# A change to a kernel

A Trainium2 kernel in raw Bass. Each change is traced through the code before it is run; then its result is given, and at the end why.

## The inputs

From the reference program:

~~~python
D_MODEL = 2048
BATCH = 1
SEQ = 256
DEPTH = 1
POOL_WIDTH = D_MODEL // 2
POOL_WINDOWS = (2, 4, 8, 16)
POOL_GROUPS = len(POOL_WINDOWS)
POOL_GROUP_DIM = POOL_WIDTH // POOL_GROUPS
SB_HEAD_DIM = 128
SB_HEADS = (D_MODEL // 2) // SB_HEAD_DIM
SB_WIDTH = SB_HEADS * SB_HEAD_DIM
N_BRANCHES = 2
IN_WIDTH = POOL_WIDTH + 3 * SB_WIDTH + N_BRANCHES * D_MODEL
D_FF = 4 * D_MODEL
Q_BLOCK = 128
N_MOD = 6
EPS = 1e-6
ATTN_WIDTH = D_MODEL // 2
ATTN_HEAD_DIM = 128
ATTN_HEADS = ATTN_WIDTH // ATTN_HEAD_DIM
DILATED_BRANCHES = ((128, 1), (512, 4), (2048, 16))
ROPE_THETA = 500000.0
ROPE_DIM = ATTN_HEAD_DIM // 4
HG_WIDTH = D_MODEL - ATTN_WIDTH
HG_EXPAND = 128
HG_HEADS = HG_WIDTH // HG_EXPAND
HG_CHUNK = 64
MIX_WIDTH = ATTN_WIDTH + HG_WIDTH
IN_COLS = 3 * ATTN_WIDTH + 4 * HG_WIDTH
D_FF_2 = 4 * D_MODEL
_drawn_inputs = setup_inputs
def setup_inputs(seed=0):
    out = dict(first_inputs(seed))
    for name, value in second_inputs(seed + 1).items():
        if name != "x":
            out[name + "_2"] = value
    return out
def setup_inputs(seed=0):
    import zlib
    import numpy as np
    out = dict(_drawn_inputs(seed))
    spreads = {}
    factors = {'norm1_w': 5.295,
     'q_norm_w': 8.0,
     'k_norm_w': 8.0,
     'pool_scale': 3.775,
     'norm1_w_2': 4.807,
     'q_norm_w_2': 8.0,
     'k_norm_w_2': 8.0,
     'attn_out_norm_w_2': 36.458,
     'hg_lb_logits_2': 8.0,
     'hg_norm_w_2': 8.0,
     'norm2_w_2': 11.031,
     'norm2_w': 3.852}
    for name, (base, spread) in spreads.items():
        noise = np.random.default_rng([zlib.crc32(name.encode()), seed]).standard_normal(out[name].shape)
        drawn = base * np.exp(spread * noise) if base else spread * noise
        out[name] = __import__('jax').numpy.asarray(drawn.astype(out[name].dtype))
    for name, factor in factors.items():
        out[name] = (out[name] * factor).astype(out[name].dtype)
    return out
~~~

## The kernel

This version passes the check below. Parts that the changes do not touch are left out, as marked.

~~~python
from contextlib import ExitStack
import numpy as np
import concourse.bass as bass
from concourse import mybir
F32 = mybir.dt.float32
F32R = mybir.dt.float32r
I32 = mybir.dt.int32
ALU = mybir.AluOpType
ACT = mybir.ActivationFunctionType
AX = mybir.AxisListType.X
D = 2048
S = 256
KT = D // 128
EPS = 1e-6
# ... lines 15 to 22 left out
class Op:
    def __init__(self, eng, sem=None, value=0):
        self.eng, self.sem, self.value, self.used = eng, sem, value, False
class Queues:
# ... lines 27 to 30 left out
    def put(self, eng, fn, waits):
        op = Op(eng, self.sems[eng])
        for w in waits:
            w.used = True
        self.q[eng].append((waits, fn, op))
        return op
    def pe(self, fn, *waits):
        return self.put("pe", fn, waits)
    def act(self, fn, *waits):
        return self.put("act", fn, waits)
    def dve(self, fn, *waits):
        return self.put("dve", fn, waits)
    def pool(self, fn, *waits):
        return self.put("pool", fn, waits)
    def dma(self, eng, sem, out, in_, *waits):
        n = self.counts[id(sem)] = self.counts.get(id(sem), 0) + 16
        op = Op("dma", sem, n)
        for w in waits:
            w.used = True
        self.q[eng].append((waits, lambda e: e.dma_start(out, in_), op))
# ... lines 51 to 58 left out
    def play(self, name, e):
        seen = {}
        for waits, fn, op in self.q[name]:
            need = {}
            for w in waits:
# ... lines 64 to 76 left out
def constants():
    i = np.arange(128)
    s, t = i[:, None], i[None, :]
    sq = {
# ... lines 81 to 91 left out
    for w in (2, 4, 8, 16):
        src, dst = p[:, None], p[None, :]
# ... lines 94 to 119 left out
def two_pi_parts(scale):
    import math
    left = [math.pi * 2 * scale]
    parts = []
    rest = 2 * math.pi
    for bits in (9, 9, 9):
# ... lines 126 to 128 left out
        parts.append(v * scale)
        rest -= v
    parts.append(float(np.float32(rest)) * scale)
    return parts
def program(nc, I, C, out):
    ctx = ExitStack()
    with ctx:
        Q = Queues(nc, ctx)
        pe, act, dve, pool = Q.pe, Q.act, Q.dve, Q.pool
        def sb(name, shape, dt=F32, stack=ctx):
            return stack.enter_context(nc.sbuf_tensor(name, shape, dt))
        def sem(name):
            return ctx.enter_context(nc.semaphore(name))
        PS = ctx.enter_context(nc.psum_tensor("PS", [128, 8, 512], F32))
        RAW = sb("RAW", [128, NR, 1024])
        WH = sb("WH", [128, NH, 1024], F32R)
        WL = sb("WL", [128, NH, 1024], F32R)
        AH = sb("AH", [128, KT, S], F32R)
        AL = sb("AL", [128, KT, S], F32R)
        X = sb("X", [128, 2, D])
        ACC = sb("ACC", [128, D])
        G = sb("G", [128, D])
        SQ = sb("SQ", [128, 2 * 128])
        VC = sb("VC", [128, 112])
# ... lines 153 to 162 stand in the diff
        misc = {}
        def load(name, dst, src, *waits):
            if name not in misc:
                misc[name] = sem("s_" + name)
            return Q.dma("pool", misc[name], dst, src, *waits)
        def mm(o, l, r, start, stop, *waits):
            return pe(lambda e: e.matmul(o, l, r, start=start, stop=stop, skip_group_check=True), *waits)
        def tr(o, i, *waits):
            return pe(lambda e: e.transpose(o, i, ident), *waits)
        def tt(o, a, b, op, *waits):
            return dve(lambda e: e.tensor_tensor(o, a, b, op), *waits)
        def ts(o, a, s1, s2, op0, op1, *waits):
            if s2 is None:
                return dve(lambda e: e.tensor_scalar(o, a, s1, None, op0), *waits)
            return dve(lambda e: e.tensor_scalar(o, a, s1, s2, op0, op1), *waits)
        def stt(o, a, s, b, op0, op1, *waits):
            return dve(lambda e: e.scalar_tensor_tensor(out=o, in0=a, scalar=s, in1=b, op0=op0, op1=op1), *waits)
        def af(o, i, f, *waits, **kw):
            return act(lambda e: e.activation(o, i, f, **kw), *waits)
        def red(o, i, op, *waits):
            return dve(lambda e: e.tensor_reduce(o, i, AX, op), *waits)
        f32 = lambda ap: ap.bitcast(F32)
        plan = []
        def plan_w(name, w, k0, nk, n0):
            for k in range(k0, k0 + nk, 2):
                src = w[k * 128:(k + 2) * 128, n0:n0 + 512].rearrange("(t p) n -> p t n", p=128)
                plan.append(("w", name, src))
        def ada_chunks(w, g, blk):
            v = w.rearrange("(p t) n -> p t n", t=16)
            return [("a", (blk, g, t, h), v[:, t, g * D + h * 1024:g * D + (h + 1) * 1024])
                    for t in range(16) for h in range(2)]
        def spread(part, groups, a, b):
            todo = [c for g in groups for c in g + [None] * 6][:-6]
            n, mixed, done = b - a, list(part[:a]), 0
            for i, item in enumerate(part[a:b]):
                mixed.append(item)
                while done * n < (i + 1) * len(todo):
                    if todo[done] is not None:
                        mixed.append(todo[done])
                    done += 1
            return mixed + list(part[b:])
# ... lines 204 to 218 left out
        ada1 = [ada_chunks(I["w_ada"][0], g, 0) for g in range(6)]
        ada2 = [ada_chunks(I["w_ada_2"][0], g, 1) for g in range(6)]
        seg_in1(range(0, 16))
        for n in range(4):
            plan_w("aup", I["w_a_up"][0], 0, 8, n * 512)
        for n in range(4):
            plan_w("bup", I["w_b_up"][0], 0, 8, n * 512)
        for n in range(4):
            plan_w("wo", I["w_o"][0], 0, 16, n * 512)
        head_plan, plan = plan, []
# ... lines 229 to 232 left out
        for n in range(4):
            plan_w("out2", I["w_out_2"][0], 8, 8, n * 512)
        for n in range(4):
            plan_w("out2", I["w_out_2"][0], 0, 8, n * 512)
        in2_plan, plan = plan, []
# ... lines 238 to 244 stand in the diff
        raw_rel = [[] for _ in range(NR)]
        w_rel = [[] for _ in range(NH)]
        state = {"emit": 0, "w": 0, "got": 0}
# ... lines 248 to 254 left out
        def emit_next():
            j = state["emit"]
            state["emit"] += 1
            kind, info, src = plan[j]
            slot = j % NR
            flat = RAW[:, slot, :]
            if kind == "w":
                d = Q.dma("sp", raw_sem[slot], flat.rearrange("p (t n) -> p t n", t=2), src, *raw_rel[slot])
                b = state["w"] % NH
                state["w"] += 1
                hi = af(WH[:, b, :], flat, ACT.Copy, d, *w_rel[b])
                lo = tt(WL[:, b, :], flat, f32(WH[:, b, :]), ALU.subtract, hi, d, *w_rel[b])
                raw_rel[slot] = [hi, lo]
                conv.append((info, b, hi, lo))
                return True
            d = Q.dma("sp", raw_sem[slot], flat, src, *raw_rel[slot])
# ... lines 271 to 341 left out
        for name, n in rows:
            src = I[name][0].rearrange("(r c) -> r c", c=128)
# ... lines 344 to 350 left out
        def vc(name, t=0):
            return VC[:, vcol[name] + t:vcol[name] + t + 1]
# ... lines 353 to 364 left out
        def load_gate(blk, g):
            src = I["b_ada" if blk == 0 else "b_ada_2"][0:1, g * D:(g + 1) * D].partition_broadcast(128)
# ... lines 367 to 380 left out
        def finish_ada(blk, g, ops):
# ... lines 382 to 389 left out
            dst = 4 * blk + {0: 1, 1: 0, 3: 3, 4: 2}[g]
# ... lines 391 to 412 left out
        def linear(name, nk, hi, lo, ready, evac, k0=0, late=False):
            b = 2 * (pair[0] % 2)
            pair[0] += 1
            for k in range(0, nk, 2):
                _, s, h, l = get(name)
                for kk in range(2):
                    kt = k0 + k + kk
                    wh = WH[:, s, kk * 512:(kk + 1) * 512]
                    wl = WL[:, s, kk * 512:(kk + 1) * 512]
                    for t in range(2):
                        o = PS[:, b + t, :]
                        first, last = k + kk == 0, k + kk == nk - 1
                        ah, al = hi[:, kt, t * 128:(t + 1) * 128], lo[:, kt, t * 128:(t + 1) * 128]
                        w = [h, l, *ready[kt]] + (bank_rel[b + t] if first else [])
                        mm(o, ah, wh, first, False, *w)
                        mm(o, ah, wl, False, False)
                        m = mm(o, al, wh, False, last)
                w_rel[s] = [m]
                if k + 2 < nk:
                    after_chunk()
            finish_block(b, evac, m, late)
        def linear_t(name, hi, lo, ready, evac):
            b = 2 * (pair[0] % 2)
            pair[0] += 1
            for k in range(0, KT, 2):
                _, s, h, l = get(name)
                for kk in range(2):
                    kt = k + kk
                    first, last = kt == 0, kt == KT - 1
                    for j in range(4):
# ... lines 443 to 445 left out
                        w = [h, l, *ready[kt]] + (bank_rel[b + j // 2] if first else [])
                        mm(o, wh, hi[:, kt, :], first and j % 2 == 0, False, *w)
                        mm(o, wh, lo[:, kt, :], False, False)
                        m = mm(o, wl, hi[:, kt, :], False, last)
                w_rel[s] = [m]
# ... lines 451 to 470 stand in the diff
                    cols = slice(n * 512, (n + 1) * 512)
                    sc = SS[:, 10 + t:11 + t]
                    if t == 0:
                        ops[t, n] = ts(xn[:, t, cols], X[:, t, cols], sc, None, ALU.mult, None, r)
                    else:
                        ops[t, n] = af(xn[:, t, cols], X[:, t, cols], ACT.Copy, r, scale=sc)
            return ops
        def normed_t(mod, hi, lo, xn, h, x_ops, dst_rel, ready):
# ... lines 479 to 484 stand in the diff
                    o = PS[:, bk, (k % 2) * 256:(k % 2) * 256 + 256]
                    for t in range(2):
                        w = bank_rel[bk] if k % 2 == 0 and t == 0 else []
                        m = tr(o[:, t * 128:(t + 1) * 128], xn[:, t, k * 128:(k + 1) * 128], xs[t, k // 4], lq, *w)
                vs = []
                for k in (k2, k2 + 1):
                    o = PS[:, bk, (k % 2) * 256:(k % 2) * 256 + 256]
                    vs.append(ts(h[:, k % 4, :], o, a_col[:, k:k + 1], b_col[:, k:k + 1], ALU.mult, ALU.add,
# ... lines 493 to 503 stand in the diff
            try:
                next(gen)
                side.append(gen)
# ... lines 507 to 513 left out
        def split_from_psum(ps, hi, lo, scale, *waits):
            if scale is None:
                c = af(hi, ps, ACT.Copy, *waits)
                l = tt(lo, ps, f32(hi), ALU.subtract, c)
            else:
                c = af(hi, ps, ACT.Copy, *waits, scale=scale)
                l = stt(lo, ps, scale, f32(hi), ALU.mult, ALU.subtract, c)
# ... lines 521 to 525 left out
        def squares(dump, t, n, *waits):
            return af(dump, X[:, t, n * 512:(n + 1) * 512], ACT.Square, *waits, accum_out=SS[:, 4 * t + n:4 * t + n + 1])
        def squares_later(ops, rel, dump, t, n, x):
            def emit():
                ops[t, n] = squares(dump, t, n, x)
                rel[t] = [ops[t, n]]
# ... lines 532 to 538 left out
        def ff(name, hi, lo, ready, fa, fb, store):
# ... lines 540 to 545 left out
            f_ready = [None] * 16
            f_rel = [[], []]
            rel = [[], []]
# ... lines 549 to 551 left out
            def first(r):
                half = r % 2
                for cb in range(2):
                    def evac(j, ps, m, cb=cb):
                        base = 8 * half + 4 * cb + 2 * j
                        a = af(rl[:, j, :], ps, ACT.Relu, m, *rel[j])
                        hh = fa[:, base:base + 2, :].rearrange("p a b -> p (a b)")
                        ll = fb[:, base:base + 2, :].rearrange("p a b -> p (a b)")
                        c = af(hh, rl[:, j, :], ACT.Square, a, *f_rel[half])
                        s = af(fs[:, j, :], rl[:, j, :], ACT.Square, a, *rel[j])
                        l = tt(ll, fs[:, j, :], f32(hh), ALU.subtract, s, c, *f_rel[half])
                        rel[j] = [l, c]
                        f_ready[base] = f_ready[base + 1] = [c, l]
                        return [a]
                    linear_t(name + "1", hi, lo, ready, evac)
            def second(r):
                half = r % 2
                for n in range(4):
                    cols = slice(n * 512, (n + 1) * 512)
                    def evac(t, ps, m, n=n, cols=cols):
                        f_rel[half] = [m]
                        a = acc[:, t, cols]
                        if r == 0:
                            acc_op[t, n] = af(a, ps, ACT.Copy, m)
                            return [acc_op[t, n]]
                        v = tt(a, ps, a, ALU.add, m, acc_op[t, n])
                        acc_op[t, n] = v
                        if r < 7:
                            return [v]
                        p = tt(tmp[:, t, :], a, G[:, cols], ALU.mult, v, *g_now, *trel[t])
                        x = tt(X[:, t, cols], X[:, t, cols], tmp[:, t, :], ALU.add, p)
                        trel[t] = [x]
                        xout[t, n] = x
                        if not store:
                            squares_later(xout, trel, tmp[:, t, :], t, n, x)
                        if store:
                            Q.dma("pool", s_out, out[0, t * 128:(t + 1) * 128, cols], X[:, t, cols], x)
# ... lines 589 to 595 stand in the diff
                    first(r + 1)
                second(r)
# ... lines 598 to 606 stand in the diff
                r = split_from_psum(PS[:, bk, 0:256], hi[:, k, :], lo[:, k, :],
                                    None if scale is None else scale(k), m, *dst_rel)
                bank_rel[bk] = r
                ready[k] = r
                if (k + 1) % per == 0:
                    yield
        phase.close()
        at_ = ExitStack()
        BH = sb("BH", [128, KT, S], F32R, at_)
        BL = sb("BL", [128, KT, S], F32R, at_)
        UQ = sb("UQ", [128, 4, 2, 1024], F32, at_)
        SG = sb("SG", [128, 2, D], F32, at_)
        TMP = sb("TMP", [128, 2, 512], F32, at_)
        ST = sb("ST", [128, 512], F32, at_)
# ... lines 621 to 627 stand in the diff
            bk = 4 + (k2 // 2) % 3
            for k in (k2, k2 + 1):
                for t in range(2):
                    m = tr(PS[:, bk, (k % 2) * 256 + t * 128:(k % 2) * 256 + t * 128 + 128],
                           xn[:, t, k * 128:(k + 1) * 128], xs[t], lq, *(bank_rel[bk] if k == k2 and t == 0 else []))
            c = af(xT[:, k2:k2 + 2, :].rearrange("p a s -> p (a s)"), PS[:, bk, :], ACT.Copy, m)
            bank_rel[bk] = [c]
# ... lines 635 to 640 left out
        a_ready, vs = [], []
        for k in range(KT + 2):
            if k < KT:
                v = ts(xT[:, k, :], xT[:, k, :], a_col[:, k:k + 1], b_col[:, k:k + 1], ALU.mult, ALU.add,
                       xt_ops[k // 2], *mods)
                vs.append((v, af(AH[:, k, :], xT[:, k, :], ACT.Copy, v)))
            if k >= 2:
                v, c = vs[k - 2]
                l = tt(AL[:, k - 2, :], xT[:, k - 2, :], f32(AH[:, k - 2, :]), ALU.subtract, c)
                a_ready.append([c, l])
        last_norm = [a_ready[-1][1], *a_ready[-2]]
        PM = SG[:, 0, 0:1536]
# ... lines 653 to 662 left out
        def proj1(n):
            which, half = n // 2, n % 2
            def evac(t, ps, m):
                dst = UQ[:, which, t, half * 512:(half + 1) * 512]
                a = af(dst, ps, ACT.Copy, m, *last_norm, *(pool_done if which == 3 else []))
                u_ops[which, t, half] = a
                if which not in (1, 2):
                    return [a]
                s = af(TMP[:, t, :], ps, ACT.Square, m, *last_norm, *tmp_rel[t])
                r = red(MS[:, which - 1, t, half * 4:half * 4 + 4], heads(TMP[:, t, :]), ALU.add, s)
                tmp_rel[t] = [r]
                q_ms[which, t, half] = r
                return [s]
            linear("in1", 16, AH, AL, a_ready, evac, late=True)
        b_ready = [None] * 16
        def pooling():
            for g in range(4):
                for c in range(2):
                    o = PS[:, 4, c * 256:c * 256 + 256]
                    m0, m1 = PM[:, g * 384:g * 384 + 256], PM[:, g * 384 + 256:g * 384 + 384]
# ... lines 683 to 723 left out
        QKT = UQ[:, 0, 0, :].rearrange("p (b x) -> p b x", b=2)
# ... lines 725 to 728 left out
        def stick(h):
            b = h % 2
            qk, e1, e2, e3 = QKT[:, b, :], E1[:, b, :], E2[:, b, :], E3[:, b, :]
            T, Z, E, O = PS[:, 4, :], PS[:, 5, :], PS[:, 6, :], PS[:, 7, :]
# ... lines 733 to 769 left out
            b_ready[8 + h] = split_from_psum(O[:, 0:256], BH[:, 8 + h, :], BL[:, 8 + h, :], None, m)
            bank_rel[7] = b_ready[8 + h]
# ... lines 772 to 783 left out
                    except StopIteration:
                        gens.remove(g)
                yield
# ... lines 787 to 837 stand in the diff
        b1 = ExitStack()
        BH = sb("BH1", [128, KT, S], F32R, b1)
        BL = sb("BL1", [128, KT, S], F32R, b1)
        pn = ExitStack()
        h2 = [None] * KT
        xn = sb("xn1", [128, 2, D], F32, pn)
        hn = sb("hn1", [128, 4, 256], F32, pn)
        start(normed_t(1, BH, BL, xn, hn, [[xw[t, n] for n in range(4)] for t in range(2)], [a_last[0], *b_last, *m_ready[15]], h2))
        x_ops = ff("ff", BH, BL, h2, AH, AL, False)
# ... lines 847 to 861 left out
        POS = sb("POS", [128, 2], I32, b2)
# ... lines 863 to 872 left out
        a_ready = [None] * KT
# ... lines 874 to 899 left out
        def in2(n):
            if n < 6:
                which, half = n // 2, n % 2
                def evac(t, ps, m):
                    a = af(QK[:, which, t, half * 512:(half + 1) * 512], ps, ACT.Copy, m, *f_used)
                    ak_op[which, t, half] = a
                    return [a]
                return linear("in2", 16, AH, AL, a_ready, evac, late=True)
            which, half = {3: 0, 4: 1, 5: 2, 6: 3}[n // 2], n % 2
            cols = slice(half * 512, (half + 1) * 512)
            def evac(t, ps, m):
                dst = planes[which][:, t, cols]
                a_last[:] = [m]
                if which == 2:
                    hg_op[2, t, half] = af(dst, ps, ACT.Copy, m, *a_ready[15])
                    return [hg_op[2, t, half]]
                if which in (0, 3):
                    s = af(dst, ps, ACT.Sigmoid, m, *a_ready[15])
                    o = stt(dst, ps, HD ** -0.5 if which == 0 else 1.0, dst, ALU.mult, ALU.mult, s)
                    hg_op[which, t, half] = o
                    return [o]
                s = af(TS[:, t, :], ps, ACT.Sigmoid, m, *ts_rel[t])
                a = tt(TS[:, t, :], TS[:, t, :], LB[:, 1, cols], ALU.mult, s, *lb_op)
                b = tt(TS[:, t, :], TS[:, t, :], LB[:, 0, cols], ALU.add, a)
                hg_op[1, t, half] = ts(dst, TS[:, t, :], -1.0, 1.0, ALU.mult, ALU.add, b, *f_done)
                c = ts(TS[:, t, :], TS[:, t, :], 2.0 ** -64, None, ALU.max, None, b, hg_op[1, t, half])
                def log_f():
                    yield
                    yield
                    o = af(HK[:, 1, t, cols], TS[:, t, :], ACT.Ln, c, *a_ready[15])
                    hg_op[4, t, half] = o
# ... lines 931 to 937 stand in the diff
        lv3 = lambda ap: ap.rearrange("p (l s) -> p l s", s=128)
        last_t = []
        def hgrn(i):
# ... lines 941 to 953 left out
            e0 = af(EX[:, 0:512], PS[:, 4, :], ACT.Exp, m, *rel["EX"])
            e1 = af(EX[:, 512:1024], PS[:, 5, :], ACT.Exp, m2)
            c = af(XT[:, :], X7[:, 0:256], ACT.Copy, m3, *rel["XT"])
# ... lines 957 to 960 left out
                loaded.append(load("cn", CN, C["cn"], *last_t))
            yield
            nq, nk = 8 if t == 1 else 7, 7
# ... lines 964 to 975 stand in the diff
                for l in range(4 * part, 4 * part + 4):
                    o = PS[:, 6, (l % 4) * 128:(l % 4) * 128 + 128]
                    if l == 0:
# ... lines 979 to 983 left out
                v = tt(MP[:, d], PS[:, 6, :], CL[:, d], ALU.mult, m, l_cl, *rel["MP"])
# ... lines 985 to 987 left out
                p[part] = tt(MP[:, q], MP[:, q], MP[:, q2], ALU.add, v)
                if part == 0:
                    rel["XT"] = [m]
                    yield
            rel["KP"] = rel["QP"] = [m]
            if t == 1:
                m = mm(X7[:, 256:384], K7, QP[:, 896:1024], True, True, *rel["K7w"], *bank_rel[7])
                ca = af(A2[:, 128:256], X7[:, 256:384], ACT.Copy, m, *rel["A1"])
                bank_rel[7] = [ca]
                rel["K7"] = rel["QP"] = [m]
            v = tt(MP[:, 0:256], MP[:, 0:256], MP[:, 512:768], ALU.add, *p)
            v = tt(A2[:, 0:128], MP[:, 0:128], MP[:, 128:256], ALU.add, v, *rel["A0"])
            rel["MP"] = [v]
            yield
            yield
            O = X7[:, 384:512]
            m = mm(O, A2[:, 0:128], HG[:, 1, t, hs], True, t == 0, v, hg_op[2, t, hh], *bank_rel[7])
            rel["A0"] = [m]
# ... lines 1006 to 1008 left out
            o_op[t, h] = af(HG[:, 0, t, hs], O, ACT.Copy, m)
            bank_rel[7] = [o_op[t, h]]
        MS2 = SM[:, 8:40].rearrange("p (a t h) -> p a t h", a=2, t=2)
        RS2 = SM[:, 40:72].rearrange("p (a t h) -> p a t h", a=2, t=2)
        OS = SM[:, 72:88].rearrange("p (t h) -> p t h", t=2)
        OR = SM[:, 88:104].rearrange("p (t h) -> p t h", t=2)
# ... lines 1015 to 1021 left out
        loaded, trig, wb_loaded, hg_end, in2_end = [], [], [], [], []
        mix_hl = []
        mix_h, mix_a = [None] * 8, [None] * 8
        def gate_mix():
# ... lines 1026 to 1028 left out
            hg_end.extend([o_op[t, h] for t in range(2) for h in range(8)])
            hk.close()
            mix_hl.extend([sb("MHI", [128, 8, S], F32R, b2), sb("MLO", [128, 8, S], F32R, b2)])
            for half in range(2):
                cols = slice(half * 512, (half + 1) * 512)
                hh = slice(half * 4, half * 4 + 4)
                for t in range(2):
                    d = MP[:, 512 * t:512 * t + 512]
                    o = HG[:, 0, t, cols]
                    s = af(d, o, ACT.Square, *hg_end, *rel["MP"])
                    s = red(OS[:, t, hh], heads(d), ALU.add, s)
# ... lines 1040 to 1045 stand in the diff
                while (3, 1, half) not in hg_op:
                    yield
                cols = slice(half * 512, (half + 1) * 512)
                for t in range(2):
                    o = HG[:, 0, t, cols]
# ... lines 1051 to 1057 stand in the diff
            wb_loaded.append(load("wbk", WB[:, 1, :], I["k_norm_w_2"][0:1, :].partition_broadcast(128), *f_done))
            for _ in range(3):
                yield
            pf = SM[:, 104:106]
            v = dve(lambda e: e.tensor_copy(pf, POS[:, :]), l_pos)
            for t in range(2):
                o = ts(ang[:, t * 16:(t + 1) * 16], CF, pf[:, t:t + 1], None, ALU.mult, None, v, l_cf, *f_done)
            yield
            for scale in (2.0 ** 24, 2.0 ** 12, 1.0):
                magic = 12582912.0
                o = ts(kk, ang, float(1.0 / (2 * np.pi * scale)), magic, ALU.mult, ALU.add, o)
                o = ts(kk, kk, -magic, None, ALU.add, None, o)
                for part in two_pi_parts(scale):
                    o = stt(ang, kk, -part, ang, ALU.mult, ALU.add, o)
                yield
            o = ts(ang, ang, float(np.float32(np.pi)), -float(np.float32(np.pi)), ALU.min, ALU.max, o)
            r_neg = ts(r, ang, -1.0, None, ALU.mult, None, o)
            o = tt(r, r, ang, ALU.max, r_neg)
            o = ts(r, r, -1.0, float(np.pi / 2), ALU.mult, ALU.add, o)
# ... lines 1077 to 1080 left out
        def rope(half):
            nonlocal g_rel
            hh = slice(half * 4, half * 4 + 4)
            cols = slice(half * 512, (half + 1) * 512)
            for a in range(2):
                for t in range(2):
# ... lines 1087 to 1092 stand in the diff
                    v = tt(x, x, WB[:, a, :].unsqueeze(1).broadcast_to([128, 4, 128]), ALU.mult, v, *wb_loaded)
                    yield
                    x1, x2 = x[:, :, 0:16], x[:, :, 16:32]
                    c3 = cs[:, t * 16:(t + 1) * 16].unsqueeze(1).broadcast_to([128, 4, 16])
                    s3 = sn[:, t * 16:(t + 1) * 16].unsqueeze(1).broadcast_to([128, 4, 16])
# ... lines 1098 to 1102 left out
                    v = tt(x1, p[0], p[1], ALU.subtract, w0, w1, w3)
                    v = tt(x2, p[2], p[3], ALU.add, w2, w3, v)
                    rel["RT"] = [v]
                    rope_op[a, t, half] = v
                    yield
            g_rel = [*g_rel, v]
# ... lines 1109 to 1121 stand in the diff
                    m = tr(T[:, a * 256 + t * 128:a * 256 + t * 128 + 128], QK[:, a, t, hs], rope_op[a, t, h // 4], *bank_rel[4])
            c = af(qk, T, ACT.Copy, m, *q_rel[b])
            bank_rel[4] = [c]
            yield
            yield
# ... lines 1127 to 1138 stand in the diff
            rc = dve(lambda e: e.reciprocal(rr[:, 6:8], rr[:, 4:6]), s0, s1)
            yield
            yield
# ... lines 1142 to 1144 left out
            p_rel[b] = [m, s1]
            c = af(pt, W[:, 0:384], ACT.Copy, m, *pt_rel[b])
# ... lines 1147 to 1150 left out
            mm(O[:, 0:128], pt[:, 0:128], QK[:, 2, 0, hs], True, True, *w)
            mm(O[:, 128:256], pt[:, 128:256], QK[:, 2, 0, hs], False, False)
            m = mm(O[:, 128:256], pt[:, 256:384], QK[:, 2, 1, hs], False, True)
            pt_rel[b] = [m]
# ... lines 1155 to 1161 stand in the diff
        def attention_norm():
            v = []
            for t in range(2):
                w = [at_op[t, h] for h in range(8)]
                s = af(MP[:, :], QK[:, 0, t, :], ACT.Square, *w, *rel["MP"], accum_out=SM[:, 124 + t:125 + t])
                rel["MP"] = [s]
                v.append(s)
            r = rsqrt_small(SM[:, 126:128], SM[:, 124:126], 1024, *v)
            for t in range(2):
                att[t] = af(QK[:, 0, t, :], QK[:, 0, t, :], ACT.Copy, r, scale=SM[:, 126 + t:127 + t])
# ... lines 1172 to 1180 left out
        def dilated_attention():
# ... lines 1182 to 1187 left out
            yield from plain_t(lambda t, k: QK[:, 0, t, k * 128:(k + 1) * 128], lambda t, k: [att[t]],
                               AH, AL, range(8), mix_a, a_last, lambda k: vc("attn_out_norm_w_2", k), 2)
# ... lines 1190 to 1200 left out
        in2_end.append(a_last[0])
        oa_op = {}
        hg_read = [rel["XT"][0], *rel["A0"], *rel["A1"]]
# ... lines 1204 to 1220 stand in the diff
                x = tt(X[:, t, cols], X[:, t, cols], o, ALU.add, u, *x_ops[t])
# ... lines 1222 to 1228 stand in the diff
        b2.close()
        b3 = ExitStack()
        BH2 = sb("BH2", [128, KT, S], F32R, b3)
        BL2 = sb("BL2", [128, KT, S], F32R, b3)
        pn = ExitStack()
        xn = sb("xn3", [128, 2, D], F32, pn)
        hn = sb("hn3", [128, 4, 256], F32, pn)
        h2 = [None] * KT
        x_ops = [[xw[t, n] for n in range(4)] for t in range(2)]
        start(normed_t(3, BH2, BL2, xn, hn, x_ops, [a_last[0], *x_ops[0], *x_ops[1]], h2))
        ff("fg", BH2, BL2, h2, AH, AL, True)
# ... lines 1240 to 1280 left out
~~~

## The check

Each version is built for the chip and then run in the instruction-level simulator with its race detector on. The run must end, and the outputs must be finite and agree with the reference within bounds. A version can fail by a data race, a semaphore race, a deadlock, NaN or inf, wrong values, a read of memory that it has not written, or a refusal by the build. The simulator fills memory that was never written with NaN and refuses most reads of bytes that still belong to an earlier tile.

## Change 1, to the kernel above

~~~diff
--- before.py
+++ after.py
@@ -153,10 +153,10 @@
         BC = sb("BC", [128, 192])
         CS = sb("CS", [128, 64])
         MOD = sb("MOD", [128, 8, KT])
-        SM = sb("SM", [128, 132])
+        SM = sb("SM", [128, 160])
         SS = sb("SS", [128, 12])
-        NT = sb("NT", [128, 3, 16])
-        nt_rel = []
+        NT = sb("NT", [128, 2, 3, 16])
+        nt_rel = {"pool": [], "dve": []}
         ident, ones = SQ[:, 0:128], SQ[:, 128:256]
         raw_sem = [sem(f"s_raw{i}") for i in range(NR)]
         s_out = sem("s_out")
@@ -238,7 +238,7 @@
         seg_ff("fg", I["w_ff1_2"][0], I["w_ff2_2"][0])
         fg_plan, plan = plan, []
         plan = (ada1[0] + ada1[1]
-                + spread(head_plan, [ada1[2], ada1[3], ada1[4]], 0, 180)
+                + spread(head_plan, [ada1[2], ada1[3], ada1[4]], 0, 150)
                 + spread(ff_plan, [ada1[5], ada2[0], ada2[1], ada2[3], ada2[4]], 0, 240)
                 + spread(in2_plan, [ada2[2]], 48, 112)
                 + spread(fg_plan, [ada2[5]], 0, 160))
@@ -451,20 +451,28 @@
                 if k + 2 < KT:
                     after_chunk()
             finish_block(b, evac, m, True)
-        def rsqrt_small(dst, src, n, *waits):
+        def rsqrt_small(dst, src, n, *waits, eng="pool"):
             w = dst.shape[-1]
-            x, y, z = NT[:, 0, 0:w], NT[:, 1, 0:w], NT[:, 2, 0:w]
-            a = ts(x, src, 1.0 / n, EPS, ALU.mult, ALU.add, *waits, *nt_rel)
-            o = ts(y.bitcast(I32), x.bitcast(I32), -0.5, 1597463007.0, ALU.mult, ALU.add, a, *nt_rel)
+            put = pool if eng == "pool" else dve
+            nt, rel = NT[:, 0 if eng == "pool" else 1], nt_rel[eng]
+            x, y, z = nt[:, 0, 0:w], nt[:, 1, 0:w], nt[:, 2, 0:w]
+            def scale(o, a, s1, s2, *waits):
+                return put(lambda e: e.tensor_scalar(o, a, s1, s2, ALU.mult, ALU.add), *waits)
+            def step(o, a, b, op, *waits):
+                return put(lambda e: e.tensor_tensor(o, a, b, op), *waits)
+            a = scale(x, src, 1.0 / n, EPS, *waits, *rel)
+            o = scale(y.bitcast(I32), x.bitcast(I32), -0.5, 1597463007.0, a, *rel)
+            a = scale(x, x, -0.5, 0.0, o)
             for i in range(3):
-                o = tt(z, y, y, ALU.mult, o)
-                o = stt(z, z, -0.5, x, ALU.mult, ALU.mult, o, a)
-                o = stt(dst if i == 2 else y, z, 1.5, y, ALU.add, ALU.mult, o)
-            nt_rel[:] = [o]
+                o = step(z, y, y, ALU.mult, o)
+                o = step(z, z, x, ALU.mult, o, a)
+                o = scale(z, z, 1.0, 1.5, o)
+                o = step(dst if i == 2 else y, z, y, ALU.mult, o)
+            rel[:] = [o]
             return o
         def norm_rows(xn, x_ops):
             tot = red(SS[:, 8:10], SS[:, 0:8].rearrange("p (t n) -> p t n", t=2), ALU.add, *[o for t in x_ops for o in t])
-            r = rsqrt_small(SS[:, 10:12], SS[:, 8:10], D, tot)
+            r = rsqrt_small(SS[:, 10:12], SS[:, 8:10], D, tot, eng="dve")
             ops = {}
             for n in range(4):
                 for t in range(2):
@@ -479,6 +487,13 @@
             xs = norm_rows(xn, x_ops)
             a_col, b_col, mods = mod_cols(mod)
             hrel = [[], []]
+            def low(k2, c):
+                two = hi[:, k2:k2 + 2, :].rearrange("p a s -> p (a s)")
+                h2k = h[:, k2 % 4:k2 % 4 + 2, :].rearrange("p a s -> p (a s)")
+                l = tt(lo[:, k2:k2 + 2, :].rearrange("p a s -> p (a s)"), h2k, f32(two), ALU.subtract, c, *dst_rel)
+                hrel[k2 % 4 // 2] = [l]
+                ready[k2] = ready[k2 + 1] = [c, l]
+            last = None
             for k2 in range(0, KT, 2):
                 bk = 4 + (k2 // 2) % 4
                 for k in (k2, k2 + 1):
@@ -493,11 +508,12 @@
                                  m, *mods, *hrel[k2 % 4 // 2]))
                 bank_rel[bk] = [vs[1]]
                 h2k = h[:, k2 % 4:k2 % 4 + 2, :].rearrange("p a s -> p (a s)")
-                hi2 = hi[:, k2:k2 + 2, :].rearrange("p a s -> p (a s)")
-                c = af(hi2, h2k, ACT.Copy, *vs, *dst_rel)
-                l = tt(lo[:, k2:k2 + 2, :].rearrange("p a s -> p (a s)"), h2k, f32(hi2), ALU.subtract, c, *dst_rel)
-                hrel[k2 % 4 // 2] = [l]
-                ready[k2] = ready[k2 + 1] = [c, l]
+                c = af(hi[:, k2:k2 + 2, :].rearrange("p a s -> p (a s)"), h2k, ACT.Copy, *vs, *dst_rel)
+                if last:
+                    low(*last)
+                last = (k2, c)
+                if k2 == KT - 2:
+                    low(*last)
                 if k2 >= 4:
                     yield
         def start(gen):
@@ -589,7 +605,7 @@
                         return [v]
                     if r == 7:
                         g_now = g_op[(0 if name == "ff" else 1, 5)]
-                    linear(name + "2", 8, fa, fb, f_ready, evac, k0=8 * half, late=r < 7)
+                    linear(name + "2", 8, fa, fb, f_ready, evac, k0=8 * half, late=n < 3 or r < 7)
             first(0)
             for r in range(8):
                 if r + 1 < 8:
@@ -598,9 +614,9 @@
             g_rel = [xout[t, n] for t in range(2) for n in range(4)]
             st.close()
             return [[xout[t, n] for n in range(4)] for t in range(2)]
-        def plain_t(src, ops, hi, lo, ks, ready, dst_rel, scale=None, per=1):
+        def plain_t(src, ops, hi, lo, ks, ready, dst_rel, scale=None, per=1, banks=(4, 5, 6, 7)):
             for k in ks:
-                bk = 4 + k % 4
+                bk = banks[k % len(banks)]
                 for t in range(2):
                     w = bank_rel[bk] if t == 0 else []
                     m = tr(PS[:, bk, t * 128:(t + 1) * 128], src(t, k), *ops(t, k), *w)
@@ -621,7 +637,7 @@
         lt, neglt, nge, nones = [ST[:, 128 * i:128 * i + 128] for i in range(4)]
         xn, xT = SG, UQ[:, 2:4, :, :].rearrange("p a t n -> p (a t n)").rearrange("p (k s) -> p k s", s=S)
         sq = [af(xn[:, t, :], X[:, t, :], ACT.Square, lx, accum_out=SS[:, 8 + t:9 + t]) for t in range(2)]
-        r = rsqrt_small(SS[:, 10:12], SS[:, 8:10], D, *sq)
+        r = rsqrt_small(SS[:, 10:12], SS[:, 8:10], D, *sq, eng="dve")
         xs = [af(xn[:, t, :], X[:, t, :], ACT.Copy, r, scale=SS[:, 10 + t:11 + t]) for t in range(2)]
         xt_ops = []
         for k2 in range(0, KT, 2):
@@ -787,51 +803,51 @@
         side.append(all_heads(stick, 8, 2))
         sg_op = {}
         for n in range(4):
-            def evac(t, ps, m):
+            def evac(t, ps, m, n=n):
                 sg_op[t, n] = af(SG[:, t, n * 512:(n + 1) * 512], ps, ACT.Sigmoid, m, *pool_done)
                 return [sg_op[t, n]]
-            linear("in1", 16, AH, AL, a_ready, evac)
+            linear("in1", 16, AH, AL, a_ready, evac, late=True)
         drain_side()
         SB = UQ[:, 1:3, :, :].rearrange("p a t n -> p (a t n)").rearrange("p (t n) -> p t n", t=2)
         sb_free = [qk_raw[a, t] for a in range(2) for t in range(2)] + [e3_rel[0][0], e3_rel[1][0]]
         a_last = []
         sig = {}
         for n in range(4):
-            def evac_g(t, ps, m):
+            def evac_g(t, ps, m, n=n):
                 sig[t, n] = af(SB[:, t, n * 512:(n + 1) * 512], ps, ACT.Sigmoid, m, *sb_free)
                 a_last[:] = [m]
                 return [sig[t, n]]
-            linear("in1", 16, AH, AL, a_ready, evac_g)
+            linear("in1", 16, AH, AL, a_ready, evac_g, late=True)
         for n in range(4):
             cols = slice(n * 512, (n + 1) * 512)
-            def evac_a(t, ps, m):
+            def evac_a(t, ps, m, n=n, cols=cols):
                 sg_op[t, n] = tt(SG[:, t, cols], ps, SG[:, t, cols], ALU.mult, m, sg_op[t, n])
                 return [sg_op[t, n]]
-            linear("aup", 8, BH, BL, b_ready, evac_a)
+            linear("aup", 8, BH, BL, b_ready, evac_a, late=True)
         m_ready = [None] * KT
         for n in range(4):
             cols = slice(n * 512, (n + 1) * 512)
-            def evac_b(t, ps, m):
+            def evac_b(t, ps, m, n=n, cols=cols):
                 v = tt(SB[:, t, cols], ps, SB[:, t, cols], ALU.mult, m, sig[t, n])
                 sg_op[t, n] = tt(SG[:, t, cols], SG[:, t, cols], SB[:, t, cols], ALU.add, v, sg_op[t, n])
                 return [v]
-            linear("bup", 8, BH, BL, b_ready, evac_b, k0=8)
+            linear("bup", 8, BH, BL, b_ready, evac_b, k0=8, late=True)
             side.append(plain_t(lambda t, k: SG[:, t, k * 128:(k + 1) * 128], lambda t, k: [sg_op[t, k // 4]],
                                 AH, AL, range(4 * n, 4 * n + 4), m_ready, a_last))
-        b_last = [sg_op[0, 3], sg_op[1, 3]]
         TM = UQ[:, 0, :, 0:512]
         tm_rel = [list(pool_done) + sb_free, list(pool_done) + sb_free]
         xw = {}
         for n in range(4):
             cols = slice(n * 512, (n + 1) * 512)
-            def evac(t, ps, m):
+            def evac(t, ps, m, n=n, cols=cols):
                 v = tt(TM[:, t, :], ps, G[:, cols], ALU.mult, m, *g_op[(0, 2)], *tm_rel[t])
                 x = tt(X[:, t, cols], X[:, t, cols], TM[:, t, :], ALU.add, v, lx)
                 squares_later(xw, tm_rel, TM[:, t, :], t, n, x)
                 a_last[:] = [m]
                 return [v]
-            linear("wo", 16, AH, AL, m_ready, evac)
+            linear("wo", 16, AH, AL, m_ready, evac, late=n < 3)
         drain_side()
+        b_last = [sg_op[0, 3], sg_op[1, 3]]
         g_rel = [xw[t, n] for t in range(2) for n in range(4)]
         flush()
         at_.close()
@@ -931,7 +947,7 @@
                     ts_rel[t] = [o]
                 start(log_f())
                 return [s]
-            linear("in2", 16, AH, AL, a_ready, evac, late=which not in (1, 3))
+            linear("in2", 16, AH, AL, a_ready, evac, late=which != 3)
         rel = {k: [] for k in ("EX", "QP", "KP", "MP", "XT", "A0", "A1", "K7", "K7w", "RT")}
         rel["RT"] = f_done
         o_op = {}
@@ -964,12 +980,12 @@
             qt = XT[:, 0:128].unsqueeze(1).broadcast_to([128, nq, 128])
             kt = XT[:, 128:256].unsqueeze(1).broadcast_to([128, nk, 128])
             qp = tt(lv3(QP[:, 0:128 * nq]), lv3(EX[:, 0:128 * nq]), qt, ALU.mult, e0, e1, c, *rel["QP"])
-            yield
             kp = tt(lv3(KP[:, 0:896]), lv3(EX[:, 0:896]), kt, ALU.mult, e0, e1, c, *rel["KP"])
             rel["EX"] = [qp, kp]
             if t == 0:
                 k7 = tt(K7, EX[:, 896:1024], XT[:, 128:256], ALU.mult, e1, c, *rel["K7"])
                 rel["EX"] = rel["K7w"] = [k7]
+            yield
             yield
             p = [None, None]
             for part in range(2):
@@ -1040,6 +1056,7 @@
                     s = rsqrt_small(OR[:, t, hh], OS[:, t, hh], 128, s)
                     rel["MP"] = [s]
                     yield
+                    yield
                     q[t, half] = tt(heads(o), heads(o), wide(OR[:, t, hh], 128), ALU.mult, s)
                     yield
             for half in range(2):
@@ -1051,7 +1068,7 @@
                     hs_rdy[t, half] = tt(o, o, HG[:, 2, t, cols], ALU.mult, q[t, half], hg_op[3, t, half])
                 yield
                 yield from plain_t(lambda t, k: HG[:, 0, t, k * 128:(k + 1) * 128], lambda t, k: [hs_rdy[t, k // 4]],
-                                   *mix_hl, range(4 * half, 4 * half + 4), mix_h, hg_end, lambda k: vc("hg_norm_w_2"), 2)
+                                   *mix_hl, range(4 * half, 4 * half + 4), mix_h, hg_end, lambda k: vc("hg_norm_w_2"), 2, (4, 6))
         def angles():
             l_cf = load("cf", CF, C["freq"], *f_done)
             wb_loaded.append(load("wbq", WB[:, 0, :], I["q_norm_w_2"][0:1, :].partition_broadcast(128), *f_done))
@@ -1087,6 +1104,7 @@
                     s = af(RT, QK[:, a, t, cols], ACT.Square, ak_op[a, t, half], *rel["RT"])
                     s = red(MS2[:, a, t, hh], heads(RT), ALU.add, s)
                     rr = rsqrt_small(RS2[:, a, t, hh], MS2[:, a, t, hh], 128, s)
+                    yield
                     yield
                     x = heads(QK[:, a, t, cols])
                     v = tt(x, x, wide(RS2[:, a, t, hh], 128), ALU.mult, rr, ak_op[a, t, half])
@@ -1109,13 +1127,13 @@
         QT2 = QP[:, :].rearrange("p (b x) -> p b x", b=2)
         P2 = KP[:, 0:768].rearrange("p (b x) -> p b x", b=2)
         PT2 = EX[:, 0:768].rearrange("p (b x) -> p b x", b=2)
-        R2 = SM[:, 108:124].rearrange("p (b x) -> p b x", b=2)
-        q_rel, p_rel, pt_rel, r_rel = [hg_end, hg_end], [hg_end, hg_end], [hg_end, hg_end], [[], []]
+        R2 = SM[:, 128:160].rearrange("p (b x) -> p b x", b=4)
+        q_rel, p_rel, pt_rel, r_rel = [hg_end, hg_end], [hg_end, hg_end], [hg_end, hg_end], [[]] * 4
         at_op = {}
         def dilated(h):
             b = h % 2
             hs = slice(h * 128, (h + 1) * 128)
-            qk, p, pt, rr = QT2[:, b, :], P2[:, b, :], PT2[:, b, :], R2[:, b, :]
+            qk, p, pt, rr = QT2[:, b, :], P2[:, b, :], PT2[:, b, :], R2[:, h % 4, :]
             T, Z, W, O = PS[:, 4, :], PS[:, 5, :], PS[:, 6, :], PS[:, 7, 0:256]
             for a in range(2):
                 for t in range(2):
@@ -1127,12 +1145,14 @@
             mm(Z[:, 0:128], qk[:, 0:128], qk[:, 256:384], True, False, c, *bank_rel[5])
             q_rel[b] = [mm(Z[:, 128:384], qk[:, 128:256], qk[:, 256:512], False, False)]
             m = mm(Z[:, 0:384], ident, CN, False, True, *loaded)
-            m0 = red(rr[:, 0:1], Z[:, 0:128], ALU.max, m, *r_rel[b])
+            m0 = red(rr[:, 0:1], Z[:, 0:128], ALU.max, m, *r_rel[h % 4])
             m1 = red(rr[:, 1:2], Z[:, 128:384], ALU.max, m)
             n = ts(rr[:, 2:4], rr[:, 0:2], -INV_SQRT, None, ALU.mult, None, m0, m1)
+            yield
             x0 = af(p[:, 0:128], Z[:, 0:128], ACT.Exp, n, *p_rel[b], bias=rr[:, 2:3], scale=INV_SQRT)
             x1 = af(p[:, 128:384], Z[:, 128:384], ACT.Exp, n, *p_rel[b], bias=rr[:, 3:4], scale=INV_SQRT)
             bank_rel[5] = [x0, x1]
+            yield
             v = tt(p, p, CC, ALU.mult, x0, x1, *loaded)
             s0 = red(rr[:, 4:5], p[:, 0:128], ALU.add, v)
             s1 = red(rr[:, 5:6], p[:, 128:384], ALU.add, v)
@@ -1155,7 +1175,7 @@
             o0 = af(QK[:, 0, 0, hs], O[:, 0:128], ACT.Copy, m, rc, scale=rr[:, 6:7])
             o1 = af(QK[:, 0, 1, hs], O[:, 128:256], ACT.Copy, m, rc, scale=rr[:, 7:8])
             bank_rel[7] = [o0, o1]
-            r_rel[b] = [o0, o1]
+            r_rel[h % 4] = [o0, o1]
             at_op[0, h], at_op[1, h] = o0, o1
             yield
         att = [None, None]
@@ -1204,17 +1224,17 @@
         for n in range(4):
             while mix_h[1] is None or (n > 0 and mix_h[7] is None):
                 tick()
-            def evac(t, ps, m):
+            def evac(t, ps, m, n=n):
                 oa_op[t, n] = af(HG[:, 1 + n // 2, t, (n % 2) * 512:(n % 2) * 512 + 512], ps, ACT.Copy, m, *hg_read,
                                  *hs_rdy.values())
                 return [oa_op[t, n]]
-            linear("out2", 8, *mix_hl, mix_h, evac)
+            linear("out2", 8, *mix_hl, mix_h, evac, late=n < 3)
         drain_side()
         xw = {}
         flush()
         for n in range(4):
             cols = slice(n * 512, (n + 1) * 512)
-            def evac(t, ps, m):
+            def evac(t, ps, m, n=n, cols=cols):
                 o = HG[:, 1 + n // 2, t, (n % 2) * 512:(n % 2) * 512 + 512]
                 v = tt(o, ps, o, ALU.add, m, oa_op[t, n])
                 u = tt(o, o, G[:, cols], ALU.mult, v, *g_op[(1, 2)])
@@ -1222,7 +1242,7 @@
                 squares_later(xw, [[], []], o, t, n, x)
                 a_last[:] = [m]
                 return [v]
-            linear("out2", 8, AH, AL, mix_a, evac)
+            linear("out2", 8, AH, AL, mix_a, evac, late=n < 3)
         g_rel = [xw[t, n] for t in range(2) for n in range(4)]
         flush()
         drain_side()
~~~

### Trace

1. Hunks in order.
   - SM grows from 132 to 160 columns. NT becomes [128,2,3,16]. `nt_rel` becomes a dict.
   - The ada1 spread end moves from 180 to 150.
   - `rsqrt_small` gets a pool or dve variant.
   - `normed_t` delays the low half by one pair.
   - ff's second linear is late for n<3.
   - `plain_t` takes `banks`.
   - The first norm uses `eng="dve"`.
   - In block 1 the linears become late, closures bind `n` and `cols`, and `b_last` moves.
   - in2 `which==1` becomes late.
   - In `hgrn` a yield moves past kp and k7.
   - `gate_mix` gains a yield and uses banks (4,6). `rope` gains a yield.
   - `dilated` gets four R2 slots and two yields.
   - The out2 linears become late.

2. Space: SM adds 28*4 = 112 bytes and NT adds 48*4 = 192 bytes, 304 bytes per partition. NR and NH are in left-out lines, so no total can be formed; the growth is small.

3. `rsqrt_small`. Are the new operands legal on Pool? `nt`, `src` and `dst` in the printed calls lie in SM, SS and NT, which are SBUF; the Trainium skill's bar on GpSimd touching PSUM is not met. Values: x = src/n+EPS, y = bit guess, then x becomes -0.5x after `o` has read the old x. Each round forms z=y², z*=x, z+=1.5, y=z*y, which equals the old Newton step. Scratch is split by engine, so pool calls use NT[:,0] and dve calls NT[:,1].

4. Ordering inside it: the first `scale` waits `*rel`, the last op of the previous call on that scratch. The bit guess waits `a`, every op after it waits the latest `o`, and `step(z, z, x, ALU.mult, o, a)` waits the halved x. Pool instructions are therefore chained by semaphores, which satisfies the Trainium skill's warning that consecutive Pool instructions do not order themselves. The lambdas sit inside functions with their own arguments, so no late binding occurs.

5. Can Pool's in-order queue deadlock, since it also carries loads? Waits take Op objects that already exist, so emission order is a topological order across all queues. A pool DMA that blocks can only wait on earlier-emitted work. No cycle arises here.

6. `normed_t`. First trip k2=0: vs, c, `last=(0,c)`. k2=2: low(0). k2=4: vs waits `hrel[0]`; low(0) set it at k2=2, so h slots 0,1 are free, and then low(2) runs and the generator yields. Middle k2=6: vs waits `hrel[1]`, set by low(2) at k2=4. Last k2=14: low(12), then low(14). Can the consumer find `ready` None? At `start`, ready[0..3] exist; chunk j of `linear_t` needs 2j, 2j+1, and even one tick per `after_chunk` gives pairs up to j+1. The lag costs one pair and leaves one spare.

7. Late evacuation and closures: could the late body run after the loop variable has moved? Each changed evac that uses them now carries `n=n` and, where used, `cols=cols`. In ff, `half` and `r` belong to one `second(r)` call; at r==7 `g_now` is assigned before the linear, and late r<7 bodies return before reading it.

8. PSUM banks 0 to 3: pairs alternate, so block n+2 reuses block n's banks and reads `bank_rel` when emitted. Late evac of n must be emitted before block n+2 reads it. `finish_block` and `after_chunk` are left out; existing late uses with 8 k-tiles (ff) and 16 (in2) rely on that same emission.

9. bup's side generators look up `sg_op[t, k // 4]` when they run. Could they catch evac_a's stale op? The generator for n is appended after linear n, and the pending evac was queued before it, in `finish_block`. Whether `after_chunk` emits the pending evac before it ticks stands in left-out lines; the printed order of registration favours the evac. This is the main unproved dependence. `b_last`, which needs evac_b of n=3, moved after the wo loop and `drain_side`, when that op exists. m_ready[12..15] are needed at chunk 6 of the first wo block, after six `after_chunk` calls, which is ample.

10. TM and tmp reuse: squares of n dump into the buffer that evac n+1 writes. Evac 3 comes at block 3's end; for ff that leaves block 3's three `after_chunk` calls for the deferred square. `rel[t] = [ops[t, n]]` then guards the next write. The emission depth is left out, but the gap is not zero. The final block stays immediate, so `xw` and `xout` hold all keys before `g_rel`.

11. in2 with `which==1` late: ts_rel is set in `log_f` after two yields; the next forget-gate evac is at least a full 8-chunk block later. The call order is left out.

12. `hgrn`: kp and k7 are now emitted with qp. Are `rel["KP"]` and `rel["K7"]` up to date a yield earlier? The previous head sets KP and QP on one line, and K7 together with the final QP in the same segment. qp already relied on that at this point, so kp and k7 are equally covered.

13. `dilated`: Z is held in bank 5 over a new yield before `bank_rel[5] = [x0, x1]`. Who could write bank 5 in between? gate_mix's `plain_t` was such a writer, with k%4==1; it now gets `(4, 6)`. Another head could only reach its Z in that gap if heads ran in step; `all_heads` is partly left out, but the move to four R2 slots and `r_rel[h % 4]` fits heads started apart. With a stagger of one or more rounds and older heads first, x0 is emitted before the next Z. p_rel[b] is set about three rounds after x0, before head h+2 at a stagger of two.

14. R2 is SM[:,128:160], 4*8 columns, disjoint from 124:128 of `attention_norm`. A left-out user of 128:132 cannot be excluded. `[[]] * 4` is only reassigned by index, so sharing does no harm.

15. The other extra yields precede reads that hold their `rr` or `s` op. `while (3, 1, half) not in hg_op` and the mix_h loop absorb tick shifts. Spread to 150 fits the 192 or so head chunks, with the plan order kept.

16. No printed line gives a certain fault. The riskiest new access is Z in bank 5 held over a yield, closed for gate_mix by `(4, 6)` and for heads by their stagger. The forecast is a pass, with residual risk of a race through late emission.

Verdict before the run: it passes the check (chance of passing: 72 in 100).

### Result

The version passed the check.

## Why change 1 passed

A near version failed with a data race:

~~~text
PsumBankConflict: PSUM bank conflict (core 0): DVE READ(PS) and the earlier PE WRITE(PS) both use PSUM bank 5, partitions 0-31, and nothing orders them: the earlier instruction is PE instruction #9015 and engine DVE is only synchronized with PE instructions through #8998.
Prior Instruction I-13530 :  PE Matmult out=[dt.float32@PS_set+2688:[[4096, 128], [1, 128]]] in=[dt.float32@SQ_set:[[256, 128], [1, 128]], dt.float32@HG_set+1664:[[6144, 128], [1, 128]]] start_tensor_calc=True stop_tensor_calc=True is_transpose=True tile_size=(128, 128) tile_position=(0, 0)  update:S[s_pe]++1
[cut]
~~~

From that version to this one:

~~~diff
--- before.py
+++ after.py
@@ -615,7 +615,7 @@
             st.close()
             return [[xout[t, n] for n in range(4)] for t in range(2)]
-        def plain_t(src, ops, hi, lo, ks, ready, dst_rel, scale=None, per=1):
+        def plain_t(src, ops, hi, lo, ks, ready, dst_rel, scale=None, per=1, banks=(4, 5, 6, 7)):
             for k in ks:
-                bk = 4 + k % 4
+                bk = banks[k % len(banks)]
                 for t in range(2):
                     w = bank_rel[bk] if t == 0 else []
@@ -1069,5 +1069,5 @@
                 yield
                 yield from plain_t(lambda t, k: HG[:, 0, t, k * 128:(k + 1) * 128], lambda t, k: [hs_rdy[t, k // 4]],
-                                   *mix_hl, range(4 * half, 4 * half + 4), mix_h, hg_end, lambda k: vc("hg_norm_w_2"), 2)
+                                   *mix_hl, range(4 * half, 4 * half + 4), mix_h, hg_end, lambda k: vc("hg_norm_w_2"), 2, (4, 6))
         def angles():
             l_cf = load("cf", CF, C["freq"], *f_done)
~~~

The riskiest place is bank 5 in `dilated`. Scores are built in `Z`, read by `m0 = red(rr[:, 0:1], Z[:, 0:128], ...)` and `m1`, and then a new `yield` precedes `x0` and `x1`. Only after them comes `bank_rel[5] = [x0, x1]`. During that yield `bank_rel[5]` still names older readers, so another generator taking bank 5 waits on nothing that protects `Z`. Before change 1 no yield stood between these lines, so Z and its release were emitted together.

The near version kept the yield, but its `plain_t`, which `gate_mix` calls, used `bk = 4 + k % 4`. Its message shows that writer. PS offset 2688 is 5*512 + 128, the t=1 half in bank 5. HG offset 1664 is 1024 + 5*128, so t=1, k=5, and 4 + 5 % 4 = 5. The DVE read is likely `m0` or `m1`: DVE was synchronized with PE only through #8998, while the transpose is #9015.

This version passes `(4, 6)`, and `bk = banks[k % len(banks)]` sends odd k to bank 6, so this call never takes bank 5. Bank 4 is safe: `bank_rel[4] = [c]` follows its copy with no yield. Bank 6's release is in left-out lines. The rule, in the Trainium skill's PSUM page and the message: two engines' accesses to one bank and quadrant must be ordered.

On a chip. No chip run of this version is shown, and a pass in the simulator leaves that open.

The trace in hindsight. The forecast was right. Step 13 decided it: it found the yield before `bank_rel[5] = [x0, x1]`, named `gate_mix`'s `plain_t` at k%4==1 as the writer, and closed it with `(4, 6)`. The near version's message shows that writer, at k=5. 

Steps 8 to 11 rested on left-out `finish_block`, `after_chunk` or call order, step 13's stagger on the partly left-out `all_heads`, and step 14 on unseen users of SM. The pass settles these for the simulated run only: late emission, the stagger and the space raised no fault. It does not show which left-out line orders them.

To carry over. When a yield is added between filling a PSUM bank and recording its release, list every other generator that can take that bank during the yield and check which banks each one cycles through.
